# A change to a kernel

A Trainium2 kernel in Tile. Each change is traced through the code before it is run; then its result is given, and at the end why.

## The inputs

From the reference program:

~~~python
D_MODEL = 1024
BATCH = 1
SEQ = 512
DEPTH = 2
N_MIXERS = 3
N_A = len(range(0, DEPTH, N_MIXERS))
N_B = len(range(1, DEPTH, N_MIXERS))
N_C = len(range(2, DEPTH, N_MIXERS))
RMS_EPS = 1e-6
D_FF = 2816
HEAD_DIM = 64
ROPE_DIM = HEAD_DIM // 4
ROPE_THETA = 500000.0
ATTN_SCALE = HEAD_DIM ** -0.5
MASK_NEG = -1e30
SSM_D_INNER = 2 * D_MODEL
SSM_HEAD_DIM = 64
SSM_HEADS = SSM_D_INNER // SSM_HEAD_DIM
SSM_GROUPS = 8
SSM_STATE = 128
SSM_CONV = 4
SSM_CHUNK = 128
SSM_CONV_DIM = SSM_D_INNER + 2 * SSM_GROUPS * SSM_STATE
SSM_IN_DIM = SSM_D_INNER + SSM_CONV_DIM + SSM_HEADS
SWA_HEADS = D_MODEL // HEAD_DIM
SWA_KV_HEADS = 4
SWA_WINDOW = 128
SWA_BLOCK = 128
SWA_QKV_DIM = (SWA_HEADS + 2 * SWA_KV_HEADS) * HEAD_DIM
NSA_HEADS = D_MODEL // HEAD_DIM
NSA_KV_HEADS = 4
NSA_CMP_LEN = 32
NSA_CMP_STRIDE = 16
NSA_CMP_HIDDEN = 256
NSA_SEL_BLOCK = 64
NSA_TOP_N = 8
NSA_WINDOW = 512
NSA_Q_BLOCK = 64
kernel_name = 'hybrid_ssd_swa_nsa_macaron'
_first_inputs = setup_inputs
~~~

The reference program's inputs, by name, type and shape:

~~~text
x: float32 [1, 512, 1024]
positions: int32 [1, 512]
ln_ffn1: float32 [2, 1024]
ffn1_w_in: float32 [2, 1024, 5632]
ffn1_w_out: float32 [2, 2816, 1024]
ln_mix: float32 [2, 1024]
ln_ffn2: float32 [2, 1024]
ffn2_w_in: float32 [2, 1024, 5632]
ffn2_w_out: float32 [2, 2816, 1024]
ssm_w_in: float32 [1, 1024, 6176]
ssm_conv_w: float32 [1, 4, 4096]
ssm_conv_b: float32 [1, 4096]
ssm_dt_bias: float32 [1, 32]
ssm_a_log: float32 [1, 32]
ssm_d: float32 [1, 32]
ssm_norm_w: float32 [1, 2048]
ssm_w_out: float32 [1, 2048, 1024]
swa_w_qkv: float32 [1, 1024, 1536]
swa_b_qkv: float32 [1, 1536]
swa_sinks: float32 [1, 16]
swa_w_o: float32 [1, 1024, 1024]
swa_b_o: float32 [1, 1024]
nsa_w_in: float32 [0, 1024, 2608]
nsa_pe_k: float32 [0, 32, 64]
nsa_k_w1: float32 [0, 2048, 256]
nsa_k_w2: float32 [0, 256, 64]
nsa_pe_v: float32 [0, 32, 64]
nsa_v_w1: float32 [0, 2048, 256]
nsa_v_w2: float32 [0, 256, 64]
nsa_w_o: float32 [0, 1024, 1024]
final_norm: float32 [1024]
~~~

## The kernel

This version passes the check below. Parts that the changes do not touch are left out, as marked.

~~~python
from contextlib import ExitStack
import numpy as np
import concourse.bacc as bacc
import concourse.bass as bass
import concourse.tile as tile
from concourse import mybir
from concourse._compat import with_exitstack
from concourse.bass_utils import run_bass_kernel_spmd
F32 = mybir.dt.float32
F32R = mybir.dt.float32r
I32 = mybir.dt.int32
AF = mybir.ActivationFunctionType
ALU = mybir.AluOpType
D = 1024
S = 512
KT = D // 128
DFF = 2816
FT = DFF // 128
EPS = 1e-6
# ... lines 20 to 26 stand in the diff
P_LN = 0
P_CW = P_LN + 56
P_CB = P_CW + 128
P_NW = P_CB + 32
P_BQ = P_NW + 16
P_BO = P_BQ + 12
P_DTB = P_BO + 8
P_AL = P_DTB + 32
P_D = P_AL + 32
# ... lines 36 to 50 stand in the diff
    plan = []
    def cols_over_k(w, ks, cols):
        plan.append((w, [rows(k) for k in ks], cols))
# ... lines 54 to 59 stand in the diff
            for ks in (range(0, 8), range(8, 16), range(16, 22)):
                cols_over_k(wo, ks, rows(m))
    def mamba():
        wi, wo = ("ssm_w_in", 0), ("ssm_w_out", 0)
# ... lines 64 to 90 stand in the diff
    mamba()
    ffn(2, 0)
    ffn(1, 1)
    swa()
    ffn(2, 1)
# ... lines 96 to 102 stand in the diff
    wpool = ctx.enter_context(tc.tile_pool(name="w", bufs=3))
    mpool = ctx.enter_context(tc.tile_pool(name="m", bufs=1))
    psum = ctx.enter_context(tc.tile_pool(name="ps", bufs=1, space=bass.MemoryType.PSUM))
    dram = ctx.enter_context(tc.tile_pool(name="scr", bufs=1, space=bass.MemoryType.DRAM))
    def m4(shape, dt=F32, name="m"):
        return mpool.tile(shape, dt, name=name, tag="m4", bufs=22)
    def t2(shape, dt=F32, name="t"):
        return mpool.tile(shape, dt, name=name, tag="t2", bufs=7)
    def sm(shape, dt=F32, name="s", bufs=3):
        return mpool.tile(shape, dt, name=name, tag="sm_" + name, bufs=bufs)
    def mm(shape, name="mm"):
        return psum.tile(shape, F32, name=name, tag="mm", bufs=4)
    def big(shape, name="big"):
        return psum.tile(shape, F32, name=name, tag="big", bufs=2)
    state = {"load": 0, "split": 0, "off": 0}
    raws, split = {}, {}
    def load_w():
        i = state["load"]
# ... lines 121 to 127 stand in the diff
    def split_w(eng=None):
        i = state["split"]
        if i >= len(WIDTHS):
            return
# ... lines 132 to 140 stand in the diff
    used = [0]
# ... lines 142 to 163 stand in the diff
    mask = cst[:, C_MASK:C_MASK + 256]
    one = cst[:, C_ONE:C_ONE + 1]
    def pcol(i):
        return par[:, i:i + 1]
    x = [None] * KT
    norm = {}
    def make_x(k, n):
        w = pcol(P_LN + n * 8 + k)
        if k == 0:
            norm["ss"] = sm([128, S], name="ss", bufs=1)
        if n < 6:
            xt = cpool.tile([128, 2, S], F32R, name=f"x{k}", tag=f"x{k}", bufs=1)
            act.activation(xt[:, 0, :], h[k], AF.Copy, scale=w)
            dve.scalar_tensor_tensor(xt[:, 1, :], h[k], w, xt[:, 0, :].bitcast(F32),
                                     op0=ALU.mult, op1=ALU.subtract)
        else:
            xt = cpool.tile([128, S], F32, name=f"y{k}", tag=f"x{k}", bufs=1)
            act.activation(xt, h[k], AF.Copy, scale=w)
        x[k] = xt
        ss = norm["ss"]
        if k == 0:
            act.activation(ss, h[k], AF.Square)
        else:
# ... lines 187 to 196 stand in the diff
        for _ in range(3):
# ... lines 198 to 219 stand in the diff
        pe.matmul(ps, wlo, xt[:, 0, :], start=False, stop=last)
    def project(eng=None):
        hi, lo = next_w(eng)
        ps = mm([128, S])
        for k in range(KT):
# ... lines 225 to 236 stand in the diff
            dve.tensor_mul(t, pu, t)
            g = m4([128, 2, S], F32R, name="g")
            act.copy(g[:, 0, :], t)
# ... lines 240 to 260 stand in the diff
                mm3(ps, ws[j][0][:, sl], ws[j][1][:, sl], pair[j], j == 0, j == 1)
            if last and bias is not None:
                dve.scalar_tensor_tensor(h[m], ps, pcol(bias + m), h[m], op0=ALU.add, op1=ALU.add)
            else:
                dve.tensor_add(h[m], ps, h[m])
# ... lines 266 to 272 stand in the diff
            return [mm([128, n], name="psz") for _ in range(4)]
        dtt = sm(rowp, name="dtt", bufs=1)
        dtds = sm(rowp, name="dtds", bufs=1)
        acs = sm(rowp, name="acs", bufs=1)
        ee = sm(rowp, name="ee", bufs=1)
        cd = sm(rowp, name="cd", bufs=1)
        actr = dram.tile([128, 128], F32, name="actr")
        def z_evac(pz):
            zs = m4([128, 4, 256], name="zs")
            for c in range(4):
# ... lines 283 to 291 stand in the diff
            dve.scalar_tensor_tensor(tb, ta, -1.0, ta, op0=ALU.mult, op1=ALU.min)
            act.activation(tb, tb, AF.Exp)
            ea = sm([128, 32], name="ea", bufs=1)
            act.activation(ea, par[:, P_AL:P_AL + 32], AF.Exp)
            dve.tensor_scalar(tc_, tb, 2.0, None, op0=ALU.add)
            dve.reciprocal(tc_, tc_)
            dve.tensor_mul(tb, tb, tc_)
            dve.tensor_mul(tc_, tb, tb)
            dve.tensor_scalar(dtt, tc_, 1.0 / 15.0, None, op0=ALU.mult)
            for n in (13, 11, 9, 7, 5, 3):
                dve.scalar_tensor_tensor(dtt, dtt, 1.0 / n, tc_, op0=ALU.add, op1=ALU.mult)
            dve.scalar_tensor_tensor(dtt, dtt, 1.0, tb, op0=ALU.add, op1=ALU.mult)
            dve.tensor_scalar(ta, ta, 0.0, None, op0=ALU.max)
# ... lines 305 to 316 stand in the diff
            dve.tensor_sub(tb.rearrange(flat), pt[:, 1, 0:128], acs.rearrange(flat))
            act.activation(ee, acs, AF.Exp)
            act.activation(cd.rearrange(flat), pt[:, 1, 0:128], AF.Exp)
            act.activation(tb, tb, AF.Exp)
            dve.tensor_mul(dtds, dtt, tb)
        def conv(ps, t, out):
            xp = t2([128, S + 3], name="xp")
            pool.memset(xp[:, 0:3], 0.0)
            dve.tensor_mul(xp[:, 3:], ps, rbc)
            acc = t2([128, S], name="acc")
            act.activation(acc, xp[:, 0:S], AF.Copy, scale=pcol(P_CW + t * 4))
            for j in range(1, 4):
                dve.scalar_tensor_tensor(acc, xp[:, j:j + S], pcol(P_CW + t * 4 + j), acc,
                                         op0=ALU.mult, op1=ALU.add)
            act.activation(out, acc, AF.Silu, bias=pcol(P_CB + t))
        def per_head(v, g, c0=0, c1=4):
# ... lines 333 to 339 stand in the diff
                for c in range(2):
                    r0 = (2 * u + c) * HEADS + g * 4
                    nc.sync.dma_start(a[:, c].rearrange("p r l -> p (r l)"),
# ... lines 343 to 348 stand in the diff
                sl = slice(c * 128, (c + 1) * 128)
                pe.matmul(pc[:, c, :], bc[:, 0, sl], bc[:, 1, sl], start=True, stop=True)
            dve.tensor_mul(cb[:, 0:4, :], pc, tri.unsqueeze(1).to_broadcast([128, 4, 128]))
            pb = mm([128, 4, 128], name="psbt")
# ... lines 353 to 380 stand in the diff
                pe.matmul(pst, cb[:, 4 + c, :], xds[:, c, :], start=True, stop=True)
                if c == 0:
                    act.copy(st[:, 0, :], pst)
# ... lines 384 to 398 stand in the diff
            sg = sm([128, 4], name="sg")
            for c in range(4):
                act.activation(xtok[:, c, :], y[:, c, :], AF.Square, accum_out=sg[:, c:c + 1])
# ... lines 402 to 411 stand in the diff
                    pe.transpose(pt[:, c * 128:(c + 1) * 128], y[:, c, j * 128:(j + 1) * 128], ident)
                yt = m4([128, 2, S], F32R, name="yt")
                w = pcol(P_NW + 2 * g + j)
# ... lines 415 to 462 stand in the diff
        ang = t2([128, S], name="ang")
        dve.tensor_copy(ang, pi32)
        dve.tensor_scalar(ang, ang, cst[:, C_INVF:C_INVF + 1], None, op0=ALU.mult)
        big_ = 12582912.0
        pieces = [6.25, 17.0 / 512.0]
        rest = 2 * np.pi - sum(pieces)
        p3 = round(rest * 2 ** 22) / 2 ** 22
        pieces += [p3, float(np.float32(rest - p3))]
        for mult in (4096.0, 1.0):
            n = t2([128, S], name="n")
            dve.tensor_scalar(n, ang, float(1.0 / (2 * np.pi * mult)), None, op0=ALU.mult)
            dve.tensor_scalar(n, n, big_, None, op0=ALU.add)
            dve.tensor_scalar(n, n, big_, None, op0=ALU.subtract)
            for p in pieces:
                dve.scalar_tensor_tensor(ang, n, -p * mult, ang, op0=ALU.mult, op1=ALU.add)
        pi = 3.1415925
        dve.tensor_scalar(ang, ang, pi, -pi, op0=ALU.min, op1=ALU.max)
        sn = sm([128, S], name="sn", bufs=1)
        cs = sm([128, S], name="cs", bufs=1)
        act.activation(sn, ang, AF.Sin)
        act.activation(cs, ang, AF.Sin, scale=0.5)
        act.activation(cs, cs, AF.Square)
        dve.tensor_scalar(cs, cs, -2.0, 1.0, op0=ALU.mult, op1=ALU.add)
# ... lines 486 to 497 stand in the diff
            return t
        def rope(t):
            s = t2([128, S], name="sh")
# ... lines 501 to 507 stand in the diff
            mx = sm([128, 2, 4], name="mx")
            nm = sm([128, 2, 4], name="nm")
# ... lines 510 to 521 stand in the diff
                    pe.matmul(pss[:, i, o:], q[hs, i * 128:(i + 1) * 128], kT[kv][hs, k0:(i + 1) * 128],
                              start=True, stop=True)
                for i in range(4):
                    o = 128 if i == 0 else 0
                    dve.tensor_tensor_reduce(lg[:, i, o:], pss[:, i, o:], mask[:, o:], scale=0.125,
                                             scalar=-3.0e38, op0=ALU.add, op1=ALU.max,
                                             accum_out=mx[:, a, i:i + 1])
                dve.tensor_scalar(nm[:, a, :], mx[:, a, :], sink, -1.0, op0=ALU.max, op1=ALU.mult)
                act.activation(es[:, a, :], nm[:, a, :], AF.Exp, bias=sink)
                for i in range(4):
                    o = 128 if i == 0 else 0
                    act.activation(lg[:, i, o:], lg[:, i, o:], AF.Exp, bias=nm[:, a, i:i + 1],
# ... lines 534 to 550 stand in the diff
            yt = m4([128, 2, S], F32R, name="ot")
# ... lines 552 to 587 stand in the diff
    c[:, C_ID:C_ID + 128] = np.eye(128)
    c[:, C_TRI:C_TRI + 128] = i[:, None] <= i[None, :]
    c[127, C_SEL:C_SEL + 128] = 1.0
    kk = np.arange(256)
    ok = (kk[None, :] > i[:, None]) & (kk[None, :] <= i[:, None] + 128)
    c[:, C_MASK:C_MASK + 256] = np.where(ok, 0.0, -1e30)
    inv = np.float32(500000.0) ** (-np.arange(0, 16, 2, dtype=np.float32) / np.float32(16))
    for base in (0, 64):
        c[base:base + 16, C_INVF] = np.concatenate([inv, inv])
# ... lines 597 to 600 left out
def kernel(x, positions, ln_ffn1, ffn1_w_in, ffn1_w_out, ln_mix, ln_ffn2, ffn2_w_in, ffn2_w_out,
# ... lines 602 to 606 left out
    off = 0
    for (name, layer), rws, cols in weight_plan():
        w = a[name][layer]
        if len(cols) == cols[-1] - cols[0] + 1 and np.all(np.diff(cols) == 1):
            part = np.stack([w[r][:, cols[0]:cols[-1] + 1] for r in rws], 1)
        else:
            part = np.stack([w[r][:, cols] for r in rws], 1)
        flat[off:off + part.size] = part.ravel()
        off += part.size
    def as_cols(v):
        return v.reshape(-1, 128).T
    def as_rows(v):
        return np.broadcast_to(v[None, :], (128, v.shape[0]))
    ln = [a["ln_ffn1"][0], a["ln_mix"][0], a["ln_ffn2"][0], a["ln_ffn1"][1], a["ln_mix"][1], a["ln_ffn2"][1],
# ... lines 621 to 627 stand in the diff
                                    as_cols(a["swa_b_o"][0]), as_rows(a["ssm_dt_bias"][0]),
                                    as_rows(a["ssm_a_log"][0]), as_rows(a["ssm_d"][0]), as_rows(sk)], axis=1))
    assert params.shape == (128, NPAR) and params.dtype == np.float32
    arrays = {
        "xT": np.ascontiguousarray(a["x"][0].T),
        "pos": np.ascontiguousarray(np.broadcast_to(a["positions"][0][None, :], (128, S))),
        "wflat": flat,
        "params": params,
        "consts": shape_consts(),
    }
# ... lines 638 to 645 stand in the diff
~~~

## The check

Each version is built for the chip and then run in the instruction-level simulator with its race detector on. The run must end, and the outputs must be finite and agree with the reference within bounds. A version can fail by a data race, a semaphore race, a deadlock, NaN or inf, wrong values, a read of memory that it has not written, or a refusal by the build. The simulator fills memory that was never written with NaN and refuses most reads of bytes that still belong to an earlier tile. Tile gives a tile its slot at its first write; tiles of one tag take their slots in the order in which the code first writes them, while other ready work may be reordered; a deadlock over slots is found when the kernel is built.

## Change 1, to the kernel above

~~~diff
--- before.py
+++ after.py
@@ -20,7 +20,6 @@
 NG = 8
 HEADS = 32
 CHUNKS = S // 128
-LAG = 2
 C_ID, C_TRI, C_SEL, C_MASK = 0, 128, 256, 384
 C_INVF, C_SGN, C_ONE = 640, 641, 642
 NCONST = 643
@@ -36,15 +35,32 @@
 P_SK = P_D + 32
 NPAR = P_SK + 16
 QHEADS = [(t, t + 4) if t < 4 else (t + 4, t + 8) for t in range(8)]
-SWA_ORDER = ["k0", "v0", "q0", "q1", "A0", "q2", "A1", "q3", "A2", "k1", "v1", "A3", "q4", "O0", "q5", "A4",
-             "q6", "A5", "q7", "O1", "A6", "A7", "O2", "O3"]
+def mamba_order():
+    o = ["z0", "d0", "B0", "e0", "C0", "X0", "h0", "Y0", "a0"]
+    for g in range(NG - 1):
+        n = g + 1
+        q = [f"O{g - 2}:{i}" for i in range(4)] if g >= 2 else [None] * 4
+        o += [f"z{n}", f"b{g}", f"B{n}", f"c{g}", q[0], q[1], f"C{n}", f"f{g}", f"h{n}", q[2], q[3], f"X{n}",
+              f"Y{n}", f"a{n}", f"g{g}"]
+    e = NG - 1
+    o += [f"O{e - 2}:0", f"O{e - 2}:1", f"b{e}", f"O{e - 2}:2", f"c{e}", f"O{e - 2}:3", f"f{e}",
+          f"O{e - 1}:0", f"O{e - 1}:1", f"O{e - 1}:2", f"O{e - 1}:3", f"g{e}",
+          f"O{e}:0", f"O{e}:1", f"O{e}:2", f"O{e}:3"]
+    return [t for t in o if t]
+MAMBA_ORDER = mamba_order()
+SWA_ORDER = """K0 V0 Q0 Q1 v0 a0 Q2 b0 a1 Q3 b1 c0 a2 K1 b2 c1 d0 a3 V1 b3 c2 d1 Q4 c3 d2 v1 O0:0 O0:1 Q5 d3 a4 Q6 b4 a5
+O0:2 O0:3 Q7 b5 c4 a6 O1:0 O1:1 b6 c5 d4 a7 O1:2 O1:3 b7 c6 d5 O2:0 O2:1 c7 d6 O2:2 O2:3 d7 O3:0 O3:1 O3:2 O3:3
+""".split()
+def parse(tok):
+    n, _, q = tok[1:].partition(":")
+    return tok[0], int(n), int(q or 0)
 def rows(k):
     return np.arange(k * 128, (k + 1) * 128)
 def qkv_cols(name):
     t = int(name[1:])
-    if name[0] == "q":
+    if name[0] == "Q":
         return np.concatenate([np.arange(64) + h * 64 for h in QHEADS[t]])
-    return np.arange(128) + 1024 + (256 if name[0] == "v" else 0) + t * 128
+    return np.arange(128) + 1024 + (256 if name[0] == "V" else 0) + t * 128
 def o_rows(t):
     return np.concatenate([np.arange(64) + h * 64 for h in QHEADS[t]])
 def weight_plan():
@@ -54,6 +70,10 @@
     def ffn(which, layer):
         wi, wo = (f"ffn{which}_w_in", layer), (f"ffn{which}_w_out", layer)
         for i in range(FT):
+            if (which, layer, i) == (1, 0, 0):
+                for k in range(0, KT, 2):
+                    cols_over_k(wi, (k, k + 1), np.concatenate([rows(0), DFF + rows(0)]))
+                continue
             cols_over_k(wi, range(KT), rows(i))
             cols_over_k(wi, range(KT), DFF + rows(i))
         for m in range(KT):
@@ -64,27 +84,27 @@
         def out(g):
             for j in range(2):
                 plan.append((wo, [rows(2 * g + j)], np.arange(D)))
-        for g in range(NG):
+        for tok in MAMBA_ORDER:
+            s, g, q = parse(tok)
             z = np.arange(256) + g * 256
-            if g == 0:
+            if tok == "z0":
                 zd = np.concatenate([z, 6144 + np.arange(32)])
                 for ks in (range(0, 3), range(3, 6), range(6, 8)):
                     cols_over_k(wi, ks, zd)
-            else:
+            elif s == "z":
                 for ks in (range(0, 4), range(4, 8)):
                     cols_over_k(wi, ks, z)
-            for c0 in (4096 + g * 128, 5120 + g * 128, 2048 + g * 256, 2048 + g * 256 + 128):
+            elif s in "BCXY":
+                c0 = {"B": 4096 + g * 128, "C": 5120 + g * 128, "X": 2048 + g * 256, "Y": 2176 + g * 256}[s]
                 cols_over_k(wi, range(KT), c0 + np.arange(128))
-            if g >= LAG:
-                out(g - LAG)
-        for g in range(NG - LAG, NG):
-            out(g)
+            elif s == "O" and q == 0:
+                out(g)
     def swa():
-        for s in SWA_ORDER:
-            if s[0] in "kvq":
-                cols_over_k(("swa_w_qkv", 0), range(KT), qkv_cols(s))
-            elif s[0] == "O":
-                u = int(s[1:])
+        for tok in SWA_ORDER:
+            s, u, q = parse(tok)
+            if s in "KVQ":
+                cols_over_k(("swa_w_qkv", 0), range(KT), qkv_cols(tok))
+            elif s == "O" and q == 0:
                 for t in (2 * u, 2 * u + 1):
                     plan.append((("swa_w_o", 0), [o_rows(t)], np.arange(D)))
     ffn(1, 0)
@@ -96,7 +116,7 @@
     return plan
 WIDTHS = [len(r) * len(c) for _, r, c in weight_plan()]
 @with_exitstack
-def trunk(ctx: ExitStack, tc: tile.TileContext, xT, pos, wflat, params, consts, outT):
+def trunk(ctx: ExitStack, tc: tile.TileContext, xT, pos, wflat, params, consts, out):
     nc = tc.nc
     act, dve, pool, pe = nc.scalar, nc.vector, nc.gpsimd, nc.tensor
     cpool = ctx.enter_context(tc.tile_pool(name="const", bufs=1))
@@ -121,7 +141,7 @@
         if i >= len(WIDTHS):
             return
         w, off = WIDTHS[i], state["off"]
-        r = wpool.tile([128, 1024], F32, name="wraw", tag="wraw", bufs=3)
+        r = wpool.tile([128, 1024], F32, name="wraw", tag="wraw", bufs=2)
         nc.sync.dma_start(r[:, :w], wflat[off:off + 128 * w].rearrange("(p w) -> p w", w=w))
         raws[i] = r
         state["load"], state["off"] = i + 1, off + 128 * w
@@ -132,9 +152,12 @@
         while state["load"] <= i:
             load_w()
         w, r = WIDTHS[i], raws.pop(i)
-        hi = wpool.tile([128, 1024], F32R, name="whi", tag="whi", bufs=3)
-        lo = wpool.tile([128, 1024], F32R, name="wlo", tag="wlo", bufs=3)
-        act.copy(hi[:, :w], r[:, :w])
+        hi = wpool.tile([128, 1024], F32R, name="whi", tag="whi", bufs=4)
+        lo = wpool.tile([128, 1024], F32R, name="wlo", tag="wlo", bufs=4)
+        if i < KT // 2:
+            dve.tensor_copy(hi[:, :w], r[:, :w])
+        else:
+            act.copy(hi[:, :w], r[:, :w])
         (eng or dve).tensor_sub(lo[:, :w], r[:, :w], hi[:, :w].bitcast(F32))
         split[i] = (hi, lo)
         state["split"] = i + 1
@@ -142,22 +165,26 @@
     def next_w(eng=None):
         i = used[0]
         used[0] = i + 1
-        while state["split"] <= min(i + 1, len(WIDTHS) - 1):
+        while state["split"] <= min(i + 2, len(WIDTHS) - 1):
             split_w(eng)
-        while state["load"] <= min(i + 3, len(WIDTHS) - 1):
+        while state["load"] <= min(i + 4, len(WIDTHS) - 1):
             load_w()
         return split.pop(i)
     h = [cpool.tile([128, S], F32, name=f"h{k}") for k in range(KT)]
     cst = cpool.tile([128, NCONST], F32, name="cst")
     par = cpool.tile([128, NPAR], F32, name="par")
-    nc.scalar.dma_start(par, params)
+    nc.scalar.dma_start(par[:, 0:KT], params[:, 0:KT])
     for k in range(KT):
         nc.sync.dma_start(h[k], xT[k * 128:(k + 1) * 128, :])
-        if k == 0:
+        if k % 2 == 0:
             load_w()
-        if k == 1:
-            load_w()
-    nc.scalar.dma_start(cst, consts)
+    nc.sync.dma_start(cst, consts)
+    nc.sync.dma_start(par[:, KT:], params[:, KT:])
+    ones = cpool.tile([128, 128], F32R, name="ones")
+    pool.memset(ones.bitcast(F32), 1.0 / D)
+    warm = cpool.tile([128, 1], F32, name="warm")
+    pool.memset(warm, 0.0)
+    act.activation(warm, warm, AF.Silu)
     ident = cst[:, C_ID:C_ID + 128]
     tri = cst[:, C_TRI:C_TRI + 128]
     sel = cst[:, C_SEL:C_SEL + 128]
@@ -187,10 +214,10 @@
             sq = t2([128, S], name="sq")
             act.activation(sq, h[k], AF.Square)
             pool.tensor_add(ss, ss, sq)
-    def rsqrt(y, v, n):
-        sh = sm([128, n], I32, name=f"sh{n}")
-        xh = sm([128, n], name=f"xh{n}")
-        w = sm([128, n], name=f"rw{n}")
+    def rsqrt(y, v, n, alloc):
+        sh = alloc([128, n], I32, name=f"sh{n}")
+        xh = alloc([128, n], name=f"xh{n}")
+        w = alloc([128, n], name=f"rw{n}")
         dve.tensor_scalar(sh, v.bitcast(I32), 1, None, op0=ALU.logical_shift_right)
         dve.tensor_scalar(y.bitcast(I32), sh, -1, 0x5F3759DF, op0=ALU.mult, op1=ALU.add)
         dve.tensor_scalar(xh, v, -0.5, None, op0=ALU.mult)
@@ -198,22 +225,39 @@
             dve.tensor_mul(w, xh, y)
             dve.tensor_mul(w, w, y)
             dve.scalar_tensor_tensor(y, w, 1.5, y, op0=ALU.add, op1=ALU.mult)
-    def finish_norm():
-        ss = norm["ss"]
-        ps = big([128, 4], name="psn")
-        for c in range(4):
-            pe.matmul(ps[:, c:c + 1], ss[:, c * 128:(c + 1) * 128], one, start=True, stop=True)
-        v = sm([128, 4], name="nv")
+    def token_scale(alloc, parts, c0, n):
+        ps = alloc([128, n], name="psn")
+        for c in range(n):
+            for j, ss in enumerate(parts):
+                pe.matmul(ps[:, c:c + 1], ss[:, (c0 + c) * 128:(c0 + c + 1) * 128], one,
+                          start=j == 0, stop=j == len(parts) - 1)
+        v = sm([128, n], name=f"nv{n}")
         dve.tensor_scalar(v, ps, EPS, None, op0=ALU.add)
-        rcol = sm([128, 4], name="rcol", bufs=2)
-        rsqrt(rcol, v, 4)
+        rcol = sm([128, n], name=f"rcol{n}", bufs=2)
+        rsqrt(rcol, v, n, sm)
+        return rcol
+    def spread(rcol):
         pb = big([128, S], name="psb")
         for c in range(4):
             pe.matmul(pb[:, c * 128:(c + 1) * 128], rcol[:, c:c + 1].to_broadcast([128, 128]), ident,
                       start=True, stop=True)
-        rbc = sm([128, S], name="rbc", bufs=2)
+        rbc = sm([128, S], name="rbc", bufs=1)
         act.copy(rbc, pb)
-        return rcol, rbc
+        return rbc
+    def row_scale():
+        ss = norm["ss"]
+        hi = t2([128, S], F32R, name="sshi")
+        lo = t2([128, S], F32R, name="sslo")
+        act.copy(hi, ss)
+        dve.tensor_sub(lo, ss, hi.bitcast(F32))
+        ps = big([128, S], name="psv")
+        pe.matmul(ps, ones, hi, start=True, stop=False)
+        pe.matmul(ps, ones, lo, start=False, stop=True)
+        v = t2([128, S], name="nvw")
+        dve.tensor_scalar(v, ps, EPS, None, op0=ALU.add)
+        rbc = sm([128, S], name="rbc", bufs=1)
+        rsqrt(rbc, v, S, t2)
+        return rbc
     def mm3(ps, whi, wlo, xt, first, last):
         pe.matmul(ps, whi, xt[:, 0, :], start=first, stop=False)
         pe.matmul(ps, whi, xt[:, 1, :], start=False, stop=False)
@@ -225,12 +269,25 @@
             sl = slice(k * 128, (k + 1) * 128)
             mm3(ps, hi[:, sl], lo[:, sl], x[k], k == 0, k == KT - 1)
         return ps
-    def ffn(nxt):
-        _, rbc = finish_norm()
+    def ffn(nxt, aside=None):
         gs = []
         for i in range(FT):
-            pg = project()
-            pu = project()
+            if i == 8 and aside:
+                aside()
+            if i == 0 and nxt == 1:
+                pg, pu = mm([128, S]), mm([128, S])
+                for k in range(KT):
+                    if k % 2 == 0:
+                        hi, lo = next_w()
+                    for j, ps in enumerate((pg, pu)):
+                        sl = slice((2 * (k % 2) + j) * 128, (2 * (k % 2) + j + 1) * 128)
+                        mm3(ps, hi[:, sl], lo[:, sl], x[k], k == 0, k == KT - 1)
+                rbc = spread(token_scale(big, [norm["ss"]], 0, 4))
+            else:
+                pg = project()
+                if i == 0:
+                    rbc = row_scale()
+                pu = project()
             t = t2([128, S], name="t")
             dve.tensor_mul(t, pg, rbc)
             act.activation(t, t, AF.Silu)
@@ -240,21 +297,72 @@
             dve.tensor_sub(g[:, 1, :], t, g[:, 0, :].bitcast(F32))
             gs.append(g)
         for m in range(KT):
-            ps = mm([128, S])
-            f = 0
-            for n in (8, 8, 6):
-                hi, lo = next_w()
-                for k in range(n):
-                    sl = slice(k * 128, (k + 1) * 128)
-                    mm3(ps, hi[:, sl], lo[:, sl], gs[f], f == 0, f == FT - 1)
-                    f += 1
-            t = t2([128, S], name="t")
-            dve.scalar_tensor_tensor(t, ps, 0.5, rbc, op0=ALU.mult, op1=ALU.mult)
-            dve.tensor_add(h[m], h[m], t)
-            make_x(m, nxt)
-    def out_proj(pair, last, nxt, bias):
-        ws = [next_w(), next_w()]
-        for m in range(KT):
+            if nxt < 6 or m < KT - 1:
+                ps = mm([128, S])
+                f = 0
+                for n in (8, 8, 6):
+                    hi, lo = next_w()
+                    for k in range(n):
+                        sl = slice(k * 128, (k + 1) * 128)
+                        mm3(ps, hi[:, sl], lo[:, sl], gs[f], f == 0, f == FT - 1)
+                        f += 1
+                t = t2([128, S], name="t")
+                dve.scalar_tensor_tensor(t, ps, 0.5, rbc, op0=ALU.mult, op1=ALU.mult)
+                dve.tensor_add(h[m], h[m], t)
+                make_x(m, nxt)
+            else:
+                finish(m, [next_w() for _ in range(3)], gs, rbc)
+    def finish(m, ws, gs, rbc):
+        w = pcol(P_LN + 48 + m)
+        y = cpool.tile([128, S], F32, name=f"y{m}", tag=f"x{m}", bufs=1)
+        sq = t2([128, S], name="sq")
+        x[m] = y
+        half = S // 2
+        scales = []
+        for a in range(2):
+            ts = slice(a * half, (a + 1) * half)
+            ps = mm([128, half])
+            for f in range(FT):
+                hi, lo = ws[f // 8]
+                sl = slice(f % 8 * 128, (f % 8 + 1) * 128)
+                mm3(ps, hi[:, sl], lo[:, sl], gs[f][:, :, ts], f == 0, f == FT - 1)
+            t = t2([128, half], name="t")
+            dve.scalar_tensor_tensor(t, ps, 0.5, rbc[:, ts], op0=ALU.mult, op1=ALU.mult)
+            dve.tensor_add(h[m][:, ts], h[m][:, ts], t)
+            act.activation(sq[:, ts], h[m][:, ts], AF.Square)
+            act.activation(y[:, ts], h[m][:, ts], AF.Copy, scale=w)
+            if a == 1:
+                tr = [big([128, 2, 512], name="pso"), big([128, 2, 512], name="pso"),
+                      [mm([128, 512], name="pso2") for _ in range(2)], None]
+                for c in range(2):
+                    for k in range(KT):
+                        pe.transpose(tr[c][:, k // 4, k % 4 * 128:(k % 4 + 1) * 128],
+                                     x[k][:, c * 128:(c + 1) * 128], ident)
+            scales.append(token_scale(mm, [norm["ss"], sq], 2 * a, 2))
+        for c in range(CHUNKS):
+            r = scales[c // 2][:, c % 2:c % 2 + 1]
+            o = m4([128, 2, 512], name="out")
+            if c == 2:
+                for k in range(KT):
+                    pe.transpose(tr[2][k // 4][:, k % 4 * 128:(k % 4 + 1) * 128],
+                                 x[k][:, c * 128:(c + 1) * 128], ident)
+                act.activation(o[:, 0, :], tr[2][0], AF.Copy, scale=r)
+                dve.tensor_scalar(o[:, 1, :], tr[2][1], r, None, op0=ALU.mult)
+            else:
+                if c == 3:
+                    tr[3] = big([128, 2, 512], name="pso")
+                    for k in range(KT):
+                        pe.transpose(tr[3][:, k // 4, k % 4 * 128:(k % 4 + 1) * 128],
+                                     x[k][:, c * 128:(c + 1) * 128], ident)
+                act.activation(o[:, 0, :], tr[c][:, 0, :], AF.Copy, scale=r)
+                dve.tensor_scalar(o[:, 1, :], tr[c][:, 1, :], r, None, op0=ALU.mult)
+            nc.sync.dma_start(out[c * 128:(c + 1) * 128, :], o.rearrange("p a b -> p (a b)"))
+    out_w = {}
+    def out_proj(part, n, pair, last, nxt, bias):
+        if part == 0:
+            out_w[n] = [next_w(), next_w()]
+        ws = out_w[n]
+        for m in range(2 * part, 2 * part + 2):
             ps = mm([128, S])
             sl = slice(m * 128, (m + 1) * 128)
             for j in range(2):
@@ -266,7 +374,7 @@
             if last:
                 make_x(m, nxt)
     def mamba(nxt):
-        rcol, rbc = finish_norm()
+        rcol, rbc = None, None
         rowp = [128, CHUNKS, HEADS]
         flat = "p c h -> p (c h)"
         def z_tiles(n):
@@ -283,9 +391,9 @@
                 act.activation(zs[:, c, :], pz[c][:, 0:256], AF.Silu, scale=rcol[:, c:c + 1])
             return zs
         def steps(pz):
-            ta = sm(rowp, name="ta", bufs=1)
-            tb = sm(rowp, name="tb", bufs=1)
-            tc_ = sm(rowp, name="tc", bufs=1)
+            ta = t2(rowp, name="ta")
+            tb = t2(rowp, name="tb")
+            tc_ = t2(rowp, name="tc")
             for c in range(4):
                 dve.scalar_tensor_tensor(ta[:, c, :], pz[c][:, 256:288], rcol[:, c:c + 1],
                                          par[:, P_DTB:P_DTB + 32], op0=ALU.mult, op1=ALU.add)
@@ -305,12 +413,14 @@
             dve.scalar_tensor_tensor(dtt, dtt, 2.0, ta, op0=ALU.mult, op1=ALU.add)
             dve.scalar_tensor_tensor(ta, dtt, -1.0, ea.unsqueeze(1).to_broadcast(rowp),
                                      op0=ALU.mult, op1=ALU.mult)
+            return ta, tb
+        def steps_end(ta, tb):
             pa = big([128, 128], name="psa")
             pe.matmul(pa, tri, ta.rearrange(flat), start=True, stop=True)
             dve.tensor_copy(acs.rearrange(flat), pa)
             pt = big([128, 2, 512], name="pst")
             pe.transpose(pt[:, 0, 0:128], acs.rearrange(flat), ident)
-            at = sm([128, 128], name="at", bufs=1)
+            at = t2([128, 128], name="at")
             act.copy(at, pt[:, 0, 0:128])
             nc.sync.dma_start(actr, at)
             pe.matmul(pt[:, 1, 0:128], sel, acs.rearrange(flat), start=True, stop=True)
@@ -333,7 +443,7 @@
             return v[:, c0:c1, g * 4:(g + 1) * 4].unsqueeze(3).to_broadcast([128, c1 - c0, 4, 64])
         def heads(v):
             return v.rearrange("p c (r d) -> p c r d", r=4)
-        def ssd(g, bc, xc, zs):
+        def decay(g):
             ab = []
             for u in range(2):
                 a = m4([128, 2, 4, 128], name="abc")
@@ -343,6 +453,15 @@
                                       actr[r0:r0 + 4, :].rearrange("r l -> (r l)").unsqueeze(0)
                                       .to_broadcast([128, 512]))
                 ab.append(a)
+            for u in range(2):
+                for c in range(2):
+                    for r in range(4):
+                        i = g * 4 + r
+                        dve.tensor_scalar(ab[u][:, c, r, :], ab[u][:, c, r, :],
+                                          acs[:, 2 * u + c, i:i + 1], 0.0, op0=ALU.subtract, op1=ALU.min)
+                act.activation(ab[u], ab[u], AF.Exp)
+            return ab
+        def ssd(g, ab, bc, xc, zs, pairs):
             cb = m4([128, 8, 128], name="cb")
             pc = mm([128, 4, 128], name="psc")
             for c in range(4):
@@ -353,28 +472,24 @@
             for c in range(3):
                 pe.transpose(pb[:, c, :], bc[:, 0, c * 128:(c + 1) * 128], ident)
             act.copy(cb[:, 4:7, :], pb[:, 0:3, :])
+            yield
             px = big([128, 4, 256], name="psx")
             for c in range(4):
                 for j in range(2):
                     pe.transpose(px[:, c, j * 128:(j + 1) * 128], xc[:, j, c * 128:(c + 1) * 128], ident)
             xtok = m4([128, 4, 256], name="xtok")
             act.copy(xtok, px)
+            xds = m4([128, 4, 256], name="xds")
+            dve.tensor_mul(heads(xds[:, 0:3]), heads(xtok[:, 0:3]), per_head(dtds, g, 0, 3))
             xd = m4([128, 4, 256], name="xd")
             pool.tensor_mul(heads(xd), heads(xtok), per_head(dtt, g))
-            xds = m4([128, 4, 256], name="xds")
-            dve.tensor_mul(heads(xds[:, 0:3]), heads(xtok[:, 0:3]), per_head(dtds, g, 0, 3))
             y = m4([128, 4, 256], name="y")
             pool.tensor_mul(heads(y), heads(xtok), par[:, P_D + g * 4:P_D + g * 4 + 4].unsqueeze(1)
                             .unsqueeze(3).to_broadcast([128, 4, 4, 64]))
             for u in range(2):
-                for c in range(2):
-                    for r in range(4):
-                        i = g * 4 + r
-                        dve.tensor_scalar(ab[u][:, c, r, :], ab[u][:, c, r, :],
-                                          acs[:, 2 * u + c, i:i + 1], 0.0, op0=ALU.subtract, op1=ALU.min)
-                act.activation(ab[u], ab[u], AF.Exp)
                 dve.tensor_mul(ab[u], ab[u], cb[:, 2 * u:2 * u + 2, :].unsqueeze(2)
                                .to_broadcast([128, 2, 4, 128]))
+            yield
             st = m4([128, 3, 256], name="st")
             for c in range(3):
                 pst = mm([128, 256], name="psst")
@@ -384,15 +499,16 @@
                 else:
                     dve.tensor_mul(heads(st[:, c:c + 1, :]), heads(st[:, c - 1:c, :]), per_head(cd, g, c, c + 1))
                     dve.tensor_add(st[:, c, :], pst, st[:, c, :])
+            yield
             py = big([128, 4, 256], name="psy")
             for c in range(4):
                 for r in range(4):
                     sl = slice(r * 64, (r + 1) * 64)
                     pe.matmul(py[:, c, sl], ab[c // 2][:, c % 2, r, :], xd[:, c, sl], start=True, stop=True)
-            dve.tensor_add(y, py, y)
             po = big([128, 4, 256], name="pso")
             for c in range(1, 4):
                 pe.matmul(po[:, c, :], bc[:, 1, c * 128:(c + 1) * 128], st[:, c - 1, :], start=True, stop=True)
+            dve.tensor_add(y, py, y)
             dve.tensor_mul(heads(xds[:, 1:4]), heads(po[:, 1:4]), per_head(ee, g, 1, 4))
             dve.tensor_add(y[:, 1:4], y[:, 1:4], xds[:, 1:4])
             dve.tensor_mul(y, y, zs)
@@ -402,10 +518,10 @@
             v = sm([128, 4], name="gv")
             dve.tensor_scalar(v, sg, 1.0 / 256.0, EPS, op0=ALU.mult, op1=ALU.add)
             rn = sm([128, 4], name="rn")
-            rsqrt(rn, v, 4)
+            rsqrt(rn, v, 4, sm)
             for c in range(4):
                 dve.tensor_scalar(y[:, c, :], y[:, c, :], rn[:, c:c + 1], None, op0=ALU.mult)
-            pair = []
+            yield
             for j in range(2):
                 pt = mm([128, S], name="psyt")
                 for c in range(4):
@@ -415,48 +531,71 @@
                 act.activation(yt[:, 0, :], pt, AF.Copy, scale=w)
                 dve.scalar_tensor_tensor(yt[:, 1, :], pt, w, yt[:, 0, :].bitcast(F32),
                                          op0=ALU.mult, op1=ALU.subtract)
-                pair.append(yt)
-            return pair
-        pairs = []
-        for g in range(NG):
-            if g == 0:
-                pz = z_tiles(288)
-                for k0, n in ((0, 3), (3, 3), (6, 2)):
-                    hi, lo = next_w()
-                    for kk in range(n):
-                        k = k0 + kk
-                        sl = slice(kk * 288, (kk + 1) * 288)
-                        for c in range(4):
-                            ts = slice(c * 128, (c + 1) * 128)
-                            pe.matmul(pz[c], x[k][:, 0, ts], hi[:, sl], start=k == 0, stop=False)
-                            pe.matmul(pz[c], x[k][:, 0, ts], lo[:, sl], start=False, stop=False)
-                            pe.matmul(pz[c], x[k][:, 1, ts], hi[:, sl], start=False, stop=k == KT - 1)
-                zs = z_evac(pz)
-                steps(pz)
-            else:
-                pz = z_tiles(256)
-                for k0 in (0, 4):
-                    hi, lo = next_w(pool)
+                pairs.append(yt)
+            yield
+        def z_first():
+            nonlocal rcol, rbc
+            pz = z_tiles(288)
+            for k0, n in ((0, 3), (3, 3), (6, 2)):
+                if k0 == 6:
+                    rcol = token_scale(big, [norm["ss"]], 0, 4)
+                    rbc = spread(rcol)
+                hi, lo = next_w()
+                for kk in range(n):
+                    k = k0 + kk
+                    sl = slice(kk * 288, (kk + 1) * 288)
                     for c in range(4):
                         ts = slice(c * 128, (c + 1) * 128)
-                        for kk in range(4):
-                            k = k0 + kk
-                            sl = slice(kk * 256, (kk + 1) * 256)
-                            pe.matmul(pz[c], x[k][:, 0, ts], hi[:, sl], start=k == 0, stop=False)
-                            pe.matmul(pz[c], x[k][:, 0, ts], lo[:, sl], start=False, stop=False)
-                            pe.matmul(pz[c], x[k][:, 1, ts], hi[:, sl], start=False, stop=k == KT - 1)
-                zs = z_evac(pz)
-            bc = m4([128, 2, S], name="bc")
-            xc = m4([128, 2, S], name="xc")
-            conv(project(), 16 + g, bc[:, 0, :])
-            conv(project(pool), 24 + g, bc[:, 1, :])
-            conv(project(), 2 * g, xc[:, 0, :])
-            conv(project(pool), 2 * g + 1, xc[:, 1, :])
-            pairs.append(ssd(g, bc, xc, zs))
-            if g >= LAG:
-                out_proj(pairs[g - LAG], False, None, None)
-        for g in range(NG - LAG, NG):
-            out_proj(pairs[g], g == NG - 1, nxt, None)
+                        pe.matmul(pz[c], x[k][:, 0, ts], hi[:, sl], start=k == 0, stop=False)
+                        pe.matmul(pz[c], x[k][:, 0, ts], lo[:, sl], start=False, stop=False)
+                        pe.matmul(pz[c], x[k][:, 1, ts], hi[:, sl], start=False, stop=k == KT - 1)
+            return pz
+        def z_next():
+            ws = [next_w(pool), next_w(pool)]
+            zs = m4([128, 4, 256], name="zs")
+            for c in range(4):
+                pz = mm([128, 256], name="psz")
+                ts = slice(c * 128, (c + 1) * 128)
+                for k in range(KT):
+                    hi, lo = ws[k // 4]
+                    sl = slice(k % 4 * 256, (k % 4 + 1) * 256)
+                    pe.matmul(pz, x[k][:, 0, ts], hi[:, sl], start=k == 0, stop=False)
+                    pe.matmul(pz, x[k][:, 0, ts], lo[:, sl], start=False, stop=False)
+                    pe.matmul(pz, x[k][:, 1, ts], hi[:, sl], start=False, stop=k == KT - 1)
+                act.activation(zs[:, c, :], pz, AF.Silu, scale=rcol[:, c:c + 1])
+            return zs
+        abs_, zss, bcs, xcs, pairs, chains = {}, {}, {}, {}, {}, {}
+        for tok in MAMBA_ORDER:
+            s, g, q = parse(tok)
+            if tok == "z0":
+                pz = z_first()
+                zss[0] = z_evac(pz)
+            elif s == "z":
+                zss[g] = z_next()
+            elif s == "d":
+                tatb = steps(pz)
+            elif s == "e":
+                steps_end(*tatb)
+            elif s == "B":
+                bcs[g] = m4([128, 2, S], name="bc")
+                conv(project(), 16 + g, bcs[g][:, 0, :])
+            elif s == "C":
+                conv(project(pool), 24 + g, bcs[g][:, 1, :])
+            elif s == "h":
+                abs_[g] = decay(g)
+            elif s == "X":
+                xcs[g] = m4([128, 2, S], name="xc")
+                conv(project(), 2 * g, xcs[g][:, 0, :])
+            elif s == "Y":
+                conv(project(pool), 2 * g + 1, xcs[g][:, 1, :])
+            elif s == "a":
+                pairs[g] = []
+                chains[g] = ssd(g, abs_.pop(g), bcs.pop(g), xcs.pop(g), zss.pop(g), pairs[g])
+                next(chains[g])
+            elif s in "bcfg":
+                next(chains[g])
+            elif s == "O":
+                out_proj(q, g, pairs[g], g == NG - 1, nxt, None)
     def rope_tables():
         pi32 = t2([128, S], I32, name="pi")
         nc.sync.dma_start(pi32, pos)
@@ -486,12 +625,15 @@
         dve.tensor_scalar(sn, sn, cst[:, C_SGN:C_SGN + 1], None, op0=ALU.mult)
         return cs, sn
     def swa(nxt, cs, sn):
-        _, rbc = finish_norm()
+        rbc = None
         swap = list(range(8, 16)) + list(range(8)) + list(range(16, 32))
         kT, vtok, pairs = [None, None], [None, None], [[] for _ in range(4)]
         qT = {}
         def evac(b):
+            nonlocal rbc
             ps = project()
+            if rbc is None:
+                rbc = row_scale()
             t = m4([128, S], name="qkv")
             dve.tensor_mul(t, ps, rbc)
             act.activation(t, t, AF.Identity, bias=pcol(P_BQ + b))
@@ -501,7 +643,7 @@
             dve.stream_shuffle(s, t, swap)
             dve.tensor_mul(s, s, sn)
             pool.tensor_mul(t, t, cs)
-            pool.tensor_add(t, t, s)
+            dve.tensor_add(t, t, s)
             return t
         def attend(t):
             kv, q = t // 4, qT.pop(t)
@@ -510,12 +652,13 @@
             es = sm([128, 2, 4], name="es")
             den = sm([128, 2, 4], name="den")
             rinv = sm([128, 4, 2], name="rinv")
-            po = mm([128, 4, 2, 64], name="pav")
+            lgs = []
             for a in range(2):
                 hs = slice(64 * a, 64 * a + 64)
                 sink = pcol(P_SK + 2 * t + a)
                 pss = big([128, 4, 256], name="pss")
                 lg = m4([128, 4, 256], name="lg")
+                lgs.append(lg)
                 for i in range(4):
                     k0 = max(i - 1, 0) * 128
                     o = 128 if i == 0 else 0
@@ -534,17 +677,28 @@
                                    accum_out=den[:, a, i:i + 1])
                 dve.tensor_add(den[:, a, :], den[:, a, :], es[:, a, :])
                 dve.reciprocal(rinv[:, :, a], den[:, a, :])
+            yield
+            pTs = []
+            for a in range(2):
                 pp = big([128, 8, 128], name="pp")
                 for b in range(1, 8):
-                    pe.transpose(pp[:, b, :], lg[:, b // 2, (b % 2) * 128:(b % 2 + 1) * 128], ident)
+                    pe.transpose(pp[:, b, :], lgs[a][:, b // 2, (b % 2) * 128:(b % 2 + 1) * 128], ident)
                 pT = m4([128, 8, 128], name="pT")
                 act.copy(pT[:, 1:8, :], pp[:, 1:8, :])
+                pTs.append(pT)
+            yield
+            po = mm([128, 4, 2, 64], name="pav")
+            for a in range(2):
+                hs = slice(64 * a, 64 * a + 64)
                 for i in range(4):
                     if i:
-                        pe.matmul(po[:, i, a, :], pT[:, 2 * i, :], vtok[kv][:, i - 1, hs], start=True, stop=False)
-                    pe.matmul(po[:, i, a, :], pT[:, 2 * i + 1, :], vtok[kv][:, i, hs], start=i == 0, stop=True)
+                        pe.matmul(po[:, i, a, :], pTs[a][:, 2 * i, :], vtok[kv][:, i - 1, hs],
+                                  start=True, stop=False)
+                    pe.matmul(po[:, i, a, :], pTs[a][:, 2 * i + 1, :], vtok[kv][:, i, hs],
+                              start=i == 0, stop=True)
             o = t2([128, 4, 2, 64], name="o")
             dve.tensor_mul(o, po, rinv.unsqueeze(3).to_broadcast([128, 4, 2, 64]))
+            yield
             pt = mm([128, S], name="pot")
             for i in range(4):
                 pe.transpose(pt[:, i * 128:(i + 1) * 128], o[:, i].rearrange("p a d -> p (a d)"), ident)
@@ -552,36 +706,38 @@
             act.copy(yt[:, 0, :], pt)
             dve.tensor_sub(yt[:, 1, :], pt, yt[:, 0, :].bitcast(F32))
             pairs[t // 2].append(yt)
-        for s in SWA_ORDER:
-            n = int(s[1:])
-            if s[0] == "q":
+            yield
+        chains = {}
+        for tok in SWA_ORDER:
+            s, n, part = parse(tok)
+            if s == "Q":
                 qT[n] = rope(evac(n))
-            elif s[0] == "k":
+            elif s == "K":
                 kT[n] = rope(evac(8 + n))
-            elif s[0] == "v":
-                vt = evac(10 + n)
+            elif s == "V":
+                vT = evac(10 + n)
+            elif s == "v":
                 pv = mm([128, 4, 128], name="pv")
                 for c in range(4):
-                    pe.transpose(pv[:, c, :], vt[:, c * 128:(c + 1) * 128], ident)
+                    pe.transpose(pv[:, c, :], vT[:, c * 128:(c + 1) * 128], ident)
                 vtok[n] = m4([128, 4, 128], name="vtok")
                 act.copy(vtok[n], pv)
-            elif s[0] == "A":
-                attend(n)
+            elif s == "a":
+                chains[n] = attend(n)
+                next(chains[n])
+            elif s in "bcd":
+                next(chains[n])
             else:
-                out_proj(pairs[n], n == 3, nxt, P_BO)
+                out_proj(part, n, pairs[n], n == 3, nxt, P_BO)
     for k in range(KT):
         make_x(k, 0)
     ffn(1)
     mamba(2)
     ffn(3)
-    cs, sn = rope_tables()
-    ffn(4)
-    swa(5, cs, sn)
+    tables = []
+    ffn(4, lambda: tables.extend(rope_tables()))
+    swa(5, *tables)
     ffn(6)
-    _, rbc = finish_norm()
-    for k in range(KT):
-        (pool if k % 3 == 2 else dve).tensor_mul(x[k], x[k], rbc)
-        nc.sync.dma_start(outT[k * 128:(k + 1) * 128, :], x[k])
 def shape_consts():
     c = np.zeros((128, NCONST), np.float32)
     i = np.arange(128)
@@ -621,7 +777,7 @@
           a["final_norm"]]
     cw = a["ssm_conv_w"][0].reshape(4, 32, 128).transpose(2, 1, 0).reshape(128, 128)
     bq = np.stack([a["swa_b_qkv"][0][qkv_cols(n)] for n in
-                   [f"q{t}" for t in range(8)] + ["k0", "k1", "v0", "v1"]], 1)
+                   [f"Q{t}" for t in range(8)] + ["K0", "K1", "V0", "V1"]], 1)
     sk = a["swa_sinks"][0][np.array(QHEADS).reshape(-1)]
     params = np.ascontiguousarray(np.concatenate(
         [as_cols(v) for v in ln] + [cw, as_cols(a["ssm_conv_b"][0]), as_cols(a["ssm_norm_w"][0]), bq,
@@ -638,8 +794,8 @@
     nc = bacc.Bacc("TRN2", target_bir_lowering=False, num_devices=1)
     aps = [nc.dram_tensor(n, v.shape, mybir.dt.from_np(v.dtype), kind="ExternalInput").ap()
            for n, v in arrays.items()]
-    out = nc.dram_tensor("outT", (D, S), F32, kind="ExternalOutput").ap()
+    out = nc.dram_tensor("out", (S, D), F32, kind="ExternalOutput").ap()
     with tile.TileContext(nc) as tc:
         trunk(tc, *aps, out)
     r = run_bass_kernel_spmd(nc, [arrays], core_ids=[0])
-    return np.ascontiguousarray(r.results[0]["outT"].T)[None]
+    return r.results[0]["out"][None]
~~~

### Trace

1. Hunks in order.
   - `LAG` goes; `MAMBA_ORDER`, a new `SWA_ORDER` and `parse` arrive; `qkv_cols` tests upper case.
   - `weight_plan`: the first FFN block becomes four pieces; mamba and SWA follow the tokens.
   - Tag `wraw` goes 3 to 2 buffers, `whi`/`wlo` 3 to 4; lookahead is split i+2, load i+4.
   - Start: `par` is loaded in two parts, four early `load_w`; new `ones` and `warm`.
   - `finish_norm` becomes `token_scale`, `spread`, `row_scale`; `rbc` drops to one buffer; `rsqrt` takes an allocator.
   - `ffn`: `aside`, first-block path, `finish`, which writes `out` token-major.
   - `out_proj` runs in four parts; `ssd` and `attend` become generators; `ta`, `tb`, `tc`, `at` move to `t2`.
   - Host: output shape (S, D), bias names.

2. Weight plan against use. The first block lists `(k, k+1)` with 256 columns: each piece is [128, 2, 256], width 512. The reader takes `(2 * (k % 2) + j) * 128`: k=0 gives 0 and 128, k=1 gives 256 and 384. That matches gate and up. Only `ffn(1)` has `nxt == 1`, and only (1,0,0) has the special plan. In mamba, z, B, C, X, Y and `O…:0` pull weights in both the plan and the loop over the same list. At g=2 the list holds O0, at g=6 O4, and the tail holds O5, O6, O7. In SWA, K, V, Q and `O:0` pull in both. No shift arises.

3. Generator steps. `ssd` yields five times, for a, b, c, f, g; each g has one of each, including 7. `attend` yields four times, for a, b, c, d. O0 follows d0 and d1, O1 follows d2 and d3, O2 follows d4 and d5, O3 follows d7. a4 follows K1 and Q4, c4 follows v1, and `vT` is consumed by v0 before V1 replaces it. Every pair exists when read.

4. Can `whi` with four slots lock? `out_w[n]` keeps indices i, i+1 from part 0 to part 3. Between parts 1 and 2 in mamba, C takes i+2 and its `next_w` asks for split i+4. Slots then hold i, i+1, i+2, i+3. Split i+4 waits for a slot; C's matmuls need only i+2 and go on, after which i+2 is released. In SWA, Q5 and Q6 are i+2 and i+3 between O0 parts; i+4 and i+5 follow their releases. `z_next` holds two, with splits to j+3: four. `finish` holds the last three. Each waiting copy has an earlier reader that can free a slot.

5. Does `wraw` with two slots lock at the start? Four `load_w` calls precede any split. Loads 0 and 1 fill the slots; load 2, at k=4, waits for split 0. On the sync queue h5 to h7 stand after it in the code, and `make_x` for k=5 to 7 stands before split 0 on VectorE. In strict code order that would be a cycle. However, h5's DMA has its own buffer and is ready, and split 0 needs only raw 0 and free `whi`/`wlo` slots; both may be scheduled past the blocked load. Of these loads, only those of tag `wraw` keep their order. The cycle does not form. In the steady state split i+2 and load i+4 leave two raw tiles.

6. `m4` has 22 slots. Mamba, middle g: group g holds zs, bc, xc, two ab, cb (6). z(g+1) adds 1, b adds xtok, xds, xd, y (11), B adds 1, c adds st (13), and two older pairs add 4: 17. f ends most of these before h(g+1). SWA stays near 10. An FFN holds 22 `g` tiles; `finish` writes its first `out` tile after the last matmuls that read them, which do not wait on `out`. No lock.

7. `t2` has 7. `row_scale` uses sshi, sslo, nvw, sh, xh, rw: six. `steps` keeps ta, tb, tc while B0 adds xp and acc, then at: six. `rinv`, three buffers: after c4, a6 leaves 5 and 6 live, and c5 precedes a7. It fits.

8. PSUM: mm 4 banks plus big 2×2 banks is eight, as before. `z_first` holds four mm; `psn` and `psb` use big. In `finish`, tr[0] and tr[1] take both big slots; tr[3] waits for the c=0 copies, which have `o` and `scales`. `pso2` takes two mm slots after earlier ps tiles are read.

9. Accumulation in `token_scale`: column c starts with j=0 and ends with the last j before column c+1 starts. The Trainium skill's PSUM page states that a first matmul clears bits over the bank but keeps data, so finished columns survive. `pg` and `pu` interleave in different banks.

10. Space, in bytes per partition. m4 90112; t2 7×2080=14560; weights 10×4096=40960; h 16384; x 32768; cst 2592; par 1472; ones 512; warm 32. Sum 199392. ss, rbc, sn, cs 8192; dtt, dtds, acs, ee, cd 2560; ea 128: 210272. Small ones: rsqrt for n=4 and n=2 576, nv 192, rcol 128, sg/gv/rn 288, five attention tags 480: 1664. Total 211936. The Trainium skill's SBUF page gives about 208 KiB usable, about 212,800: about 900 bytes spare.

11. Written before read? `par[:, 0:KT]` covers `make_x(k, 0)`; the rest of `par` and `cst` are loaded before their users. `sq` in `finish` is written half by half; at a=0 `token_scale` reads columns 0 to 255, at a=1 256 to 511. tr[0] and tr[1] read `x[7]` columns 0 to 255, written at a=0. `actr` and `acs` come in e0, before h0. `rbc` and `rcol` are set in `z_first` before B0 and d0.

12. Values. `ss` holds k=0 to 6 when `finish` adds `sq` for k=7. `ones` is 1/1024, exact, and hi plus lo keeps the sum. With `sel`-free broadcasting by `ones`, each partition gets the mean. Output: token rows, features at `k // 4`, `k % 4`, scaled per token; the host no longer transposes. Moving `y`'s add after `po` changes nothing.

13. Legality. `pool.memset(ones.bitcast(F32), …)` writes SBUF, and the tile is then read as F32R. The Trainium skill does not say whether a float32r operand must be rounded by its producer; 1/1024 needs no rounding. GpSimd touches no PSUM in the new lines: splits and memsets are SBUF. `rbc` with one buffer: each new one is written after the former phase's last reader in code order. `ss` likewise.

14. Weighing: no certain fault was found. The riskiest new access is load 2 into two `wraw` slots before any split, closed by split 0 needing only raw 0 (`dve.tensor_copy(hi[:, :w], r[:, :w])`). Remaining doubts are the margin of about 900 bytes and the builder's view of `ones`. The forecast is a pass.

Verdict before the run: it passes the check (chance of passing: 79 in 100).

### Result

The version passed the check.

## Why change 1 passed

A near version deadlocked:

~~~text
DeadlockException: Deadlock detected!
Tile psn_2489 (needed by I-2490, InstMatmult from kernel.py::231) is waiting for a slot of tag 'mm' of pool 'ps' (bufs=4); all of that tag's slots are held by psz_2403, psz_2404, psz_2405, psz_2406.
Tile whi_2673 (needed by I-2674, InstTensorCopy from kernel.py::159) is waiting for a slot of tag 'whi' (without tag= or offset=, a tile's tag is its name) of pool 'w' (bufs=4); all of that tag's slots are held by whi_2448, whi_2519, whi_2580, whi_2633.
[cut]
~~~

From that version to this one (the hunks that bear on the fault; 7 others are left out):

~~~diff
--- before.py
+++ after.py
@@ -225,6 +226,6 @@
             dve.tensor_mul(w, w, y)
             dve.scalar_tensor_tensor(y, w, 1.5, y, op0=ALU.add, op1=ALU.mult)
-    def token_scale(parts, c0, n):
-        ps = mm([128, n], name="psn")
+    def token_scale(alloc, parts, c0, n):
+        ps = alloc([128, n], name="psn")
         for c in range(n):
             for j, ss in enumerate(parts):
@@ -536,5 +539,5 @@
             for k0, n in ((0, 3), (3, 3), (6, 2)):
                 if k0 == 6:
-                    rcol = token_scale([norm["ss"]], 0, 4)
+                    rcol = token_scale(big, [norm["ss"]], 0, 4)
                     rbc = spread(rcol)
                 hi, lo = next_w()
~~~

The tightest place is `z_first`. `z_tiles(288)` takes four tiles through `mm`, whose tag has `bufs=4`. All four accumulate until `k == KT - 1`, and they are released only after `z_evac` and then `steps` have read them, both scaling with `rcol[:, c:c + 1]`. `rcol` comes from `token_scale`, called while `k0 == 6`, before that evacuation.

The near version's `token_scale` wrote `ps = mm([128, n], name="psn")`. That asked for a fifth `mm` slot: `psn` waited for a `psz` slot, and the `psz` tiles waited for the `rcol` that `psn` produces. The message names this: `psn_2489` waits on tag `mm`, held by `psz_2403` to `psz_2406`. The second line, `whi_2673`, is likely a consequence: later projections queue behind `psn` for `mm` slots and so do not free their weights.

This version calls `token_scale(big, [norm["ss"]], 0, 4)`, and `spread` also uses `big`, whose two slots are not held by the `psz` tiles. The cycle is gone. The rule is that a tile needs a free slot of its own tag at first write; it comes from the text of the check and the message, and the circular dependence comes from the code. The near version's failure is in the build, so nothing reached a chip.

The trace in hindsight. The forecast was right. Step 8 decided it: "`z_first` holds four mm; `psn` and `psb` use big" is the exact line that separates the two versions, though it did not spell out that `z_evac` needs `rcol`. Step 10's sums recount to 211936 bytes, about 900 below about 212,800, and the pass settles that they fit in the build and the builder's acceptance of `ones`. It also settles step 5's order of load 2 and split 0. Step 14 ranked that load as the riskiest access, while the near version's run shows the `psn` tag was where it broke. Step 12 rests on the left-out line that sets `C_ONE`.

To carry over. When a computation moves between the filling and the evacuation of PSUM tiles that occupy every slot of a tag, check which tag its own PSUM tile takes and whether the evacuation needs its result.
